# A change to a kernel

A Trainium2 kernel in raw Bass. Each change is traced through the code before it is run; then its result is given, and at the end why.

## The inputs

From the reference program:

~~~python
D_MODEL = 1024
BATCH = 1
SEQ = 256
DEPTH = 2
N_MEM = 256
N_A_LAYERS = DEPTH // 2
N_B_LAYERS = DEPTH - N_A_LAYERS
QBLOCK = 128
TOK_HEADS = 12
HEAD_DIM = 64
MEM_HEADS = 4
MEM_HEAD_DIM = 64
TOK_WIDTH = TOK_HEADS * HEAD_DIM
MEM_WIDTH = MEM_HEADS * MEM_HEAD_DIM
MIX_WIDTH = TOK_WIDTH + MEM_WIDTH
MLA_Q_RANK = 256
MLA_KV_RANK = 128
MLA_NOPE = 64
MLA_ROPE = 32
MLA_V = HEAD_DIM
ROPE_THETA = 10000.0
MLA_IN = MLA_Q_RANK + MLA_KV_RANK + MLA_ROPE + MEM_WIDTH
NSA_GROUPS = 2
NSA_HPG = TOK_HEADS // NSA_GROUPS
NSA_BRANCHES = 3
CMP_LEN = 32
CMP_STRIDE = 16
CMP_HIDDEN = 256
SEL_LEN = 64
SEL_TOPK = 16
WINDOW = 512
NSA_IN = TOK_WIDTH + TOK_HEADS * NSA_BRANCHES + MEM_WIDTH
NSA_KV = NSA_BRANCHES * 2 * NSA_GROUPS * HEAD_DIM
D_FF = 2816
DN_ALPHA = (2 * DEPTH) ** 0.25
DN_BETA = (8 * DEPTH) ** -0.25
LN_EPS = 1e-5
RMS_EPS = 1e-6
NEG = -1e30
FORCE_BONUS = 1e4
N_MIXERS = 2
N_A_LAYERS_2 = (DEPTH + N_MIXERS - 1) // N_MIXERS
N_B_LAYERS_2 = DEPTH // N_MIXERS
def setup_inputs(seed=0):
    out = dict(first_inputs(seed))
    for name, value in second_inputs(seed + 1).items():
        if name != "x":
            out[name + "_2"] = value
    return out
def setup_inputs(seed=0):
    import zlib
    import numpy as np
    out = dict(_drawn_inputs(seed))
    spreads = {}
    factors = {'mla_q_norm_g': 8.0,
     'mla_kv_norm_g': 8.0,
     'cmp_pos': 3.388,
     'cmp_b1': 8.0,
     'norm_g_2': 3.07,
     'hg_norm_g_2': 8.0,
     'lru_b_a_2': 50.492,
     'lru_b_x_2': 36.223,
     'final_g_2': 8.694,
     'lru_conv_b_2': 3.328}
    for name, (base, spread) in spreads.items():
        noise = np.random.default_rng([zlib.crc32(name.encode()), seed]).standard_normal(out[name].shape)
        drawn = base * np.exp(spread * noise) if base else spread * noise
        out[name] = __import__('jax').numpy.asarray(drawn.astype(out[name].dtype))
    for name, factor in factors.items():
        out[name] = (out[name] * factor).astype(out[name].dtype)
    return out
~~~

## The kernel

This version passes the check below. Parts that the changes do not touch are left out, as marked.

~~~python
import math
from contextlib import ExitStack
import numpy as np
import concourse.bass as bass
from concourse import mybir
F32 = mybir.dt.float32
U32 = mybir.dt.uint32
BF16 = mybir.dt.bfloat16
R32 = mybir.dt.float32r
ALU = mybir.AluOpType
ACT = mybir.ActivationFunctionType
AXIS = mybir.AxisListType
P = 128
T = 256
DM = 1024
KC = DM // P
TT = T // P
DEPTH = 2
D_FF = 2816
FT = D_FF // P
HEADS, HD = 12, 64
MEM_HEADS = 4
Q_RANK, KV_RANK, ROPE = 256, 128, 32
GROUPS, HPG = 2, 6
CMP_LEN, CMP_STRIDE, CMP_HIDDEN = 32, 16, 256
N_CMP = (T - CMP_LEN) // CMP_STRIDE + 1
# ... lines 27 to 30 left out
PEER_HEADS, NKEYS, TOPK = 8, 128, 16
# ... lines 32 to 36 left out
PIECE = 2048
SLOTS = 6
HALF = PIECE // 2
TILE_SLOTS = 6
Q_TILES = 2 * PEER_HEADS
U_TILES = Q_TILES
V_TILES = Q_TILES + NKEYS
LAYER_TILES = Q_TILES + 2 * NKEYS
N_TILES = DEPTH * LAYER_TILES
AHEAD = 3
GROUP = 4
N_GROUPS = T // GROUP
# ... lines 49 to 55 stand in the diff
    at = 0
    for part, n in STREAM:
        if part == name:
            return at
        at += n
    raise KeyError(name)
PIECES_BEFORE = [piece_base("lru_in"), N_PIECES]
# ... lines 63 to 72 left out
CONSTS, N_CONSTS = columns([("identity", P), ("mean", P), ("iota", P), ("ones", P), ("eps", 2)])
# ... lines 74 to 76 left out
CMP_PITCH = 16
# ... lines 78 to 83 left out
ADA_TILES = 12 * KC
ADA_STAGES = 3
ADA_PER_STAGE = ADA_TILES // ADA_STAGES
# ... lines 87 to 99 left out
    def add(self, instruction):
        instruction.then_inc(self.sem, 1)
        self.n += 1
        return self.n
    def wait(self, n=None):
        self.engine.wait_ge(self.sem, self.n if n is None else n)
def build(nc, stream, tiles_in, keys_in, ada_in, c_in, xT_in, rows_in, tables_in, final_in, params_in, consts_in, attn_in,
          masks_in, out):
    ctx = ExitStack()
    with ctx:
# ... lines 110 to 112 left out
        def S(name):
            if name not in semaphores:
                semaphores[name] = ctx.enter_context(nc.semaphore(name))
            return semaphores[name]
        ring = sb("ring", [P, SLOTS, PIECE])
# ... lines 118 to 136 left out
        identity = consts[:, CONSTS["identity"]:CONSTS["identity"] + P]
# ... lines 138 to 157 left out
            def take(self, *shape):
                at = self.at
                self.at += math.prod(shape)
                assert self.at <= self.end, (self.at, self.end)
                return carve(at, *shape, memory=self.memory)
# ... lines 163 to 169 left out
        LATE = NKEYS * T - 2 * KC * T
# ... lines 171 to 173 left out
        table = carve(LATE + KC * T, 2, DM)
# ... lines 175 to 187 left out
        tile_high = dense.take(AHEAD, HALF)
# ... lines 189 to 192 left out
        rows = Place(gate_rows_at, SLOTS * PIECE, ring_words)
# ... lines 194 to 201 left out
        ksel, kwin = shared_k[:, 0, :, :], shared_k[:, 1, :, :]
# ... lines 203 to 225 left out
        cmp_s = a.take(TT, HEADS * N_CMP)
# ... lines 227 to 232 left out
        c_row = ada.take(DM)
        ada_w = ada.take(2, DM)
        ada_prod = ada.take(2, DM)
        b = Place(ada.at, NKEYS // 2 * T)
        z2 = b.take(2 * GROUPS, T)
# ... lines 238 to 243 stand in the diff
        Y = [ctx.enter_context(nc.psum_tensor(f"gather{i}", [P, 512], F32)) for i in range(4)]
        B = [ctx.enter_context(nc.psum_tensor(f"turn{i}", [P, 512], F32)) for i in range(4)]
        piece_loaded = [S(f"piece_loaded{i}") for i in range(SLOTS)]
        piece_done = S("piece_done")
        tile_loaded = [S(f"tile_loaded{i}") for i in range(TILE_SLOTS)]
        tile_done = S("tile_done")
        def mm(out, lhsT, rhs, start, stop):
            return nc.tensor.matmul(out, lhsT, rhs, start=start, stop=stop, skip_group_check=True)
        def arrive(pe, q, turns=0):
            pe.wait_ge(piece_loaded[q % SLOTS], 16 * (q // SLOTS + 1) + 16 * turns)
        def slot(q, *shape):
            v = ring[:, q % SLOTS, :]
            if len(shape) == 2:
                return v[:, 0:shape[0] * shape[1]].rearrange("p (a b) -> p a b", b=shape[1])
            return v[:, 0:math.prod(shape)].rearrange("p (a b c) -> p a b c", b=shape[1], c=shape[2])
        def split_mm(out, q, i, b, k, high, low, start, stop):
            wh = w_high[:, 2 * (i % 2) + b, k * P:(k + 1) * P].bitcast(R32)
            wl = ring_low[:, q % SLOTS, b * HALF + k * P:b * HALF + (k + 1) * P].bitcast(R32)
            xh, xl = high.bitcast(R32), low.bitcast(R32)
            mm(out, wh, xh, start, False)
            mm(out, wh, xl, False, False)
            return mm(out, wl, xh, False, stop)
        def part_base(stage):
            return 2 * FFN_PIECES * stage
        def tile_slot(t):
            return t % LAYER_TILES % TILE_SLOTS
# ... lines 270 to 278 stand in the diff
            wl = tile_words(t, ring_low)[:, cols].bitcast(R32)
            xh, xl = high.bitcast(R32), low.bitcast(R32)
            mm(out, wh, xh, start, False)
            mm(out, wh, xl, False, False)
            return mm(out, wl, xh, False, stop)
        def project_pair(q, bank, src, ready=None):
            w = slot(q, 2, KC, P)
            for f in range(2):
                for k in range(KC):
                    if f == 0 and ready is not None:
                        ready(k)
                    last = mm(bank[:, f * T:(f + 1) * T], w[:, f, k, :], src[:, k, :], k == 0, k == KC - 1)
            return last
        def turn_home(tt, k):
            bank = B[3] if tt == 1 and k < 2 else Y[2 * tt + k // 4]
# ... lines 294 to 311 left out
        def _(sp):
            def load(q, s):
                sp.dma_start(ring[:, s, :], stream[q]).then_inc(piece_loaded[s], 16)
            sp.dma_start(hT[:, :, :], xT_in).then_inc(S("x_loaded"), 16)
            load(0, 0)
            load(1, 1)
            sp.wait_ge(S("x_loaded"), 16)
            for q in range(2, SLOTS):
                load(q, q)
            rounds = PIECES_BEFORE[0] // SLOTS
            with sp.Fori(1, rounds) as i:
                for s in range(SLOTS):
                    sp.wait_ge(piece_done, i * SLOTS + (s + 1 - SLOTS))
                    load(i * SLOTS + s, s)
            for q in range(rounds * SLOTS, PIECES_BEFORE[0]):
                sp.wait_ge(piece_done, q - SLOTS + 1)
                load(q, q % SLOTS)
            def load_tile(t, turns=0):
                sp.dma_start(tile_words(t), tiles_in[t + TILE_SLOTS * turns])\
                    .then_inc(tile_loaded[tile_slot(t)], 16)
            def experts(l):
# ... lines 333 to 341 stand in the diff
                loops = (LAYER_TILES - TILE_SLOTS) // TILE_SLOTS
                with sp.Fori(0, loops) as i:
                    for s in range(TILE_SLOTS):
                        t = t0 + TILE_SLOTS + s
                        sp.wait_ge(tile_done, i * TILE_SLOTS + (t - TILE_SLOTS + 1))
                        load_tile(t, i)
                for t in range(t0 + (loops + 1) * TILE_SLOTS, t0 + LAYER_TILES):
                    sp.wait_ge(tile_done, t - TILE_SLOTS + 1)
                    load_tile(t)
            experts(0)
            sp.wait_ge(tile_done, LAYER_TILES)
            for q in range(*PIECES_BEFORE):
                sp.wait_ge(piece_done, q - SLOTS + 1)
                load(q, q % SLOTS)
            experts(1)
            for n in range(4):
                tt, half = n // 2, slice(n % 2 * 512, (n % 2 + 1) * 512)
                sp.wait_ge(S("output_ready"), n + 1)
                sp.dma_start(out[:, tt, half], out_rows[:, tt, half]).then_inc(S("output_stored"), 16)
            sp.wait_ge(S("output_stored"), 16 * 4)
# ... lines 362 to 450 left out
        def _(pe):
# ... lines 452 to 459 left out
            def normed(i):
                e = turned(i)
                def ready(k):
                    pe.wait_ge(*first_tile(e, k))
                    pe.wait_ge(S(("input_v", "input_s")[k // 4]), KC // 2 * e + k % 4 + 1)
# ... lines 465 to 471 left out
            def ffn(m):
                q0 = piece_base(f"ffn{m}")
                t0 = FT * m
# ... lines 475 to 485 left out
                def up_first():
                    for f in range(2):
                        half(0, f, 0)
                    for k in range(KC):
                        pe.wait_ge(S("source_ready"), KC * m + k + 1)
# ... lines 491 to 512 left out
                def down_last():
                    for tt in range(TT):
                        for b in range(2):
                            for i, n, tile in ((31, 2, t0 + 18), (32, 0, t0 + 20)):
# ... lines 517 to 522 left out
                                    if tt == 1 and b == 1:
                                        last.then_inc(*((S("half_used"), 1) if j == 0 else (piece_done, 1)))
                            if 2 * tt + b < 3:
                                last.then_inc(S("bank_summed"), 1)
# ... lines 527 to 533 stand in the diff
                    down(4, 0, t0 + 4 * b, turns, first=first)
                    up(5, 0, turns)
                    up(6, 1, turns)
                    down(7, 2, t0 + 4 * b + 2, turns)
                body(0, 0, True)
                with pe.Fori(1, 4) as b:
# ... lines 540 to 542 left out
                down(28, 0, t0 + 16)
# ... lines 544 to 546 left out
            def mixer_out(m):
                q0 = piece_base(f"out{m}")
# ... lines 549 to 581 left out
            def attend(m):
# ... lines 583 to 597 left out
                def compressed_sum(h):
                    if h == 0:
                        pe.wait_ge(S("cmpT_ready"), 2)
                    half, rows = HD * (h % 2), slice(2 * CMP_PITCH * (h % 4), 2 * CMP_PITCH * (h % 4 + 1))
                    return mm(Y[h // 2 % 4][half:half + HD, 0:T], vcmp[rows, h // HPG, :],
                              probs_cT[rows, h // 4, :], False, True)
                for n in range(len(us) + 4):
# ... lines 605 to 611 left out
                    if n < len(us):
# ... lines 613 to 619 left out
                        for r, (q, k) in enumerate(u["scores"]):
                            dst = B[n % 2][:, r * w:(r + 1) * w] if len(u["scores"]) == 2 else two_rows(B[n % 2], w)
# ... lines 622 to 638 left out
                    if n >= 4:
# ... lines 640 to 642 left out
                        if u["opens"] and u["pair"] >= 4:
                            pe.wait_ge(S("mix_ready"), PAIRS * m + u["pair"] - 3)
                        acc = Y[u["pair"] % 4]
                        per_row = u["w"] // P
                        for r, half in enumerate(u["halves"]):
                            first = u["kind"] == "mla" or (r == 0 and u["tt"] != 1)
                            for s, v in enumerate(u["v"][r]):
                                at, tt = (r * per_row + s) * P, u["tts"][r]
                                last = mm(acc[half:half + HD, tt * P:(tt + 1) * P], v, probsT[:, j % 3, at:at + P],
# ... lines 652 to 654 left out
                        last.then_inc(S("head_done"), 1)
            def ready_for(m, kind):
                if kind == "mla":
# ... lines 658 to 664 stand in the diff
                    arrive(pe, q0 + i)
                    project_pair(q0 + i, B[i], hT, normed(0) if i == 0 else None).then_inc(piece_done, 1)
                pe.wait_ge(S("latent_squares"), 1)
                for k in range(2):
                    mm(B[3][:, 0:T], mean_mat, c_sq[:, k, :], k == 0, k == 1)
                mm(B[3][:, T:2 * T], mean_mat, c_sq[:, 2, :], True, True).then_inc(S("latent_sums"), 1)
                mem_kv(0, 0, 4 * KC)
                q0 = piece_base("mla_up")
# ... lines 673 to 675 left out
                for i in range(6):
                    bank = B[i % 4]
# ... lines 678 to 689 left out
                for i in range(6):
# ... lines 691 to 694 left out
                    for f in range(2):
                        last = mm(B[n % 4][0:HD, f * T:(f + 1) * T], wk[:, 2 * i + f, :], c_n[:, 2, :],
# ... lines 697 to 699 left out
                wv = slot(q0 + 2, 2, HEADS * HD // 2)
                for i in range(4):
                    n = 12 + i
                    pe.wait_ge(S("heads_s"), n - 3)
                    last = mm(B[n % 4][:, 0:384], c_n[:, 2, i // 2 * P:(i // 2 + 1) * P], wv[:, i % 2, :],
                              True, True)
# ... lines 706 to 732 stand in the diff
                for k in range(2):
                    mm(Y[1][:, 0:GROUPS * N_CMP], w[:, k, :], cmp_hid[:, k, :], k == 0, k == 1)
                for g in range(GROUPS):
                    for k in range(2):
                        last = mm(Y[2][:, g * HD:(g + 1) * HD], cmp_hid_v[:, k, g, :],
                                  w[:, 2, k * HD:(k + 1) * HD], k == 0, k == 1)
                last.then_inc(piece_done, 1)
            def nsa_projections():
                q0 = piece_base("nsa_in")
# ... lines 742 to 745 left out
                w = slot(q0 + 4, KC, HEADS * 3)
# ... lines 747 to 751 left out
            def hgrn():
# ... lines 753 to 792 left out
                for b4 in range(4):
                    pe.wait_ge(S("hg_far"), b4 + 1)
                    for j in range(4):
                        hc = 4 * b4 + j
                        h, c = hc // 2, hc % 2
                        dst = B[b4][:, j * P:(j + 1) * P]
# ... lines 799 to 829 left out
            def lru():
# ... lines 831 to 837 left out
                def gates(i):
                    arrive(pe, q0 + GATE_PIECES[i])
                    w = slot(q0 + GATE_PIECES[i], 8, 2, P)
                    for f in range(8):
                        n = 4 * i + f // 2
                        bank = B[n % 4]
# ... lines 844 to 867 left out
            def peer(l):
                t0 = LAYER_TILES * l
# ... lines 870 to 889 left out
                def project_first():
                    pe.wait_ge(S("tile_low"), t0 + 2)
                    for k in range(KC):
                        pe.wait_ge(S("source_ready"), KC * (4 + l) + k + 1)
# ... lines 894 to 996 left out
            pe.wait_ge(S("nsa_q_ready"), 4)
# ... lines 998 to 1010 left out
        def _(act):
            def run(out, in_, func, **kw):
                return nc.scalar.activation(out, in_, func, **kw)
# ... lines 1014 to 1072 left out
            def source_high(norm, src_high=src_high):
                def chunk(k):
                    if norm is not None:
                        e = turned(norm)
                        act.wait_ge(*first_tile(e, k))
                        act.wait_ge(S(("input_v", "input_s")[k // 4]), KC // 2 * e + k % 4 + 1)
                    run(src_high[:, k, :].bitcast(R32), hT[:, k, :], ACT.Copy).then_inc(S("source_high"), 1)
# ... lines 1080 to 1085 left out
            def weight_high(q, i, b, turns=0):
                if b == 0:
                    arrive(act, q, turns)
                run(w_high[:, 2 * (i % 2) + b, :].bitcast(R32), ring[:, q % SLOTS, b * HALF:(b + 1) * HALF],
                    ACT.Copy).then_inc(S("high_ready"), 1)
            def first_weights(m):
                q0 = piece_base(f"ffn{m}")
                for i in range(2):
                    for b in range(2):
                        weight_high(q0 + i, i, b)
            def ffn(m):
                q0 = piece_base(f"ffn{m}")
                def ada_sum(i, turns):
# ... lines 1099 to 1101 left out
                    run(prod, prod, ACT.Copy, accum_out=mod[:, bass.ds(tile, 1)]).then_inc(S("ada_summed"), 1)
# ... lines 1103 to 1122 left out
                if m == 0:
                    for dst, src in ((params[:, :], params_in), (consts[:, :], consts_in),
                                     (attn[:, :], attn_in), (masks[:, :], masks_in)):
                        act.dma_start(dst, src).then_inc(S("loaded"), 16)
# ... lines 1127 to 1131 left out
            def mem_keys(m):
                act.wait_ge(piece_done, piece_base(f"mem{m}") + 1)
                run(k_mem[:, :, :], Y[1][:, :], ACT.Copy).then_inc(S("mem_ready"), 1)
            def mem_values(m):
                act.wait_ge(piece_done, piece_base(f"mem{m}") + 3)
                run(v_mem[:, :, :], Y[2][:, :], ACT.Copy).then_inc(S("mem_ready"), 1)
            def attend(m):
                us, u0 = UNITS[m], UNIT_BASE[m]
                last = len(us)
                pair = 0
                for n in range(last + 5):
                    if n < last:
# ... lines 1144 to 1146 left out
                        src = two_rows(B[n % 2] if u["kind"] == "mem" else biased[:, n % 2, :], w)
# ... lines 1148 to 1171 left out
                    if n >= 5 and us[n - 5]["closes"]:
                        act.wait_ge(S("head_done"), u0 + n - 4)
                        run(oT[:, pair, :], Y[pair % 4][:, 0:T], ACT.Copy).then_inc(S("mix_ready"), 1)
                        pair += 1
                assert pair == PAIRS
            def mla():
                q0 = piece_base("mla_in")
                act.wait_ge(piece_done, q0 + 3)
                run(q_mem[:, :, :], B[2][:, :], ACT.Copy, scale=HD ** -0.5).then_inc(S("q_mem_ready"), 1)
# ... lines 1181 to 1190 left out
                for i in range(6):
                    act.wait_ge(*heads_filled(i))
                    run(qh[0:HD, 2 * i:2 * i + 2, :], B[i % 4][0:HD, :], ACT.Copy, scale=scale)\
                        .then_inc(S("heads_s"), 1)
                for i in range(6):
                    act.wait_ge(*heads_filled(i + 6))
                    run(kh[0:HD, 2 * i:2 * i + 2, :], B[(6 + i) % 4][0:HD, :], ACT.Copy)\
                        .then_inc(S("heads_s"), 1)
                for i in range(4):
                    act.wait_ge(*heads_filled(i + 12))
# ... lines 1201 to 1214 stand in the diff
                        src = src.rearrange("p (g n) -> p g n", n=N_CMP).unsqueeze(2)\
# ... lines 1216 to 1222 stand in the diff
                act.wait_ge(piece_done, q0 + 5)
                run(vsw[:, :, :], Y[0][:, :], ACT.Copy).then_inc(S("shared_s"), 1)
                act.wait_ge(piece_done, q0 + 6)
                for r in range(2):
                    rows, cols = slice(r * HD, (r + 1) * HD), slice(r * CMP_PITCH, r * CMP_PITCH + N_CMP)
                    run(kcmp[rows, :, cols], Y[1][rows, 0:GROUPS * N_CMP].rearrange("p (g n) -> p g n", n=N_CMP),
                        ACT.Copy).then_inc(S("shared_s"), 1)
                run(vcmp[:, :, :], Y[2][:, 0:GROUPS * HD], ACT.Copy).then_inc(S("shared_s"), 1)
            def nsa():
                act.wait_ge(S("lb_shifted"), 1)
                run(lb_t[:, 1, :], lb_t[:, 0, :], ACT.Exp).then_inc(S("lb_exp"), 1)
                q0 = piece_base("nsa_in")
                for i in range(4):
                    act.wait_ge(piece_done, q0 + i + 1)
                    dst = qh[:, 2 * i:2 * i + 2, :] if i < 3 else q_mem[:, :, :]
                    run(dst, B[i][:, :], ACT.Copy, scale=HD ** -0.5).then_inc(S("nsa_q_ready"), 1)
# ... lines 1239 to 1242 left out
            def hgrn():
                q0 = piece_base("hg_in")
                def take(i):
                    act.wait_ge(piece_done, q0 + i + 1)
                    dst, func = ((hg_bf, ACT.Sigmoid), (hg_bb, ACT.Sigmoid), (hg_q, ACT.Copy))[i // 4]
                    b4 = i % 4
                    run(dst[:, 4 * b4:4 * b4 + 4, :], B[b4][:, :], func).then_inc(S("hg_taken"), 1)
# ... lines 1250 to 1283 left out
                for b4 in range(4):
                    act.wait_ge(S("hg_level"), 33 + b4)
                    run(hg_far[:, 4 * b4:4 * b4 + 4, :], Y[b4][:, :], ACT.Copy).then_inc(S("hg_far"), 1)
# ... lines 1287 to 1292 left out
                for b4 in range(4):
                    act.wait_ge(S("hg_o_sums"), b4 + 1)
                    run(hg_std[:, 4 * b4:4 * b4 + 4, :], Y[b4][:, :], ACT.Sqrt, bias=eps[:, 1:2],
                        scale=float(DM / P)).then_inc(S("hg_o_std"), 1)
                take_gate_rows(0)
            def lru():
# ... lines 1299 to 1313 left out
                def gates(i):
                    for j in range(4):
# ... lines 1316 to 1320 left out
                        dst = (lru_r, lru_i)[i % 2][i // 2]
# ... lines 1322 to 1353 left out
            def peer(l):
                t0 = LAYER_TILES * l
# ... lines 1356 to 1358 left out
                def high(t, turns=0):
                    act.wait_ge(tile_loaded[tile_slot(t)], 16 * tile_turn(t) + 32 * turns)
                    run(tile_high[:, t % AHEAD, :].bitcast(R32), tile_words(t), ACT.Copy)\
                        .then_inc(S("tile_high"), 1)
                def done(t, turns=0):
# ... lines 1364 to 1375 left out
                def late(j):
# ... lines 1377 to 1390 left out
                    high(t + AHEAD)
                def hidden_high(n, turns=0):
                    run(expert_high[:, n % 4, :].bitcast(R32), slots[:, n + 12 * turns, :], ACT.Copy)\
                        .then_inc(S("expert_high"), 1)
                def down(n, turns=0):
                    if n + AHEAD >= NKEYS:
                        return
                    done(v0 + n, turns)
                    if n + AHEAD < NKEYS:
# ... lines 1400 to 1406 stand in the diff
                act.wait_ge(piece_done, PIECES_BEFORE[l])
                high(t0 + 2)
                for h in range(8):
                    for f in range(2):
                        t = t0 + 2 * h + f
                        done(t)
                        if f == 1:
                            run(peer_qT[:, 2 * h:2 * h + 2, :], B[h % 4][:, :], ACT.Copy)\
                                .then_inc(S("peer_q_ready"), 1)
                        high(t + AHEAD)
# ... lines 1417 to 1419 left out
                with act.Fori(0, 4) as i:
                    for n in range(12):
                        early(n, i)
                for n in range(48, BEFORE):
# ... lines 1424 to 1427 left out
                    if n == BEFORE - 3:
                        for j in range(3):
                            act.wait_ge(S("choices_turned"), 3 * l + j + 1)
                            run(keyed[:, j, :], Y[j][:, 0:T], ACT.Copy).then_inc(S("keyed_ready"), 1)
# ... lines 1432 to 1471 left out
        def _(dve):
# ... lines 1473 to 1480 left out
            def evacuate(i, after=None):
                for k in range(4):
                    dve.wait_ge(S("rows_turned"), turn_count(turned(i), 1, k))
                    V.tensor_scalar(hT[:, k, P:T], turn_home(1, k), gain_of(i, k), offset_of(i, k), ALU.mult, ALU.add)\
                        .then_inc(S("input_v"), 1)
# ... lines 1486 to 1492 left out
            def layer_stat(i, tt, b, ready):
                dve.wait_ge(*ready[2 * tt + b])
                if b == 0:
                    dve.wait_ge(*((S("rows_loaded"), 16) if i == 0 else (S("x_updated"), TT * (i - 1) + tt + 1)))
# ... lines 1497 to 1552 left out
            def layer_and_rms_norm(ready):
                def rows(tt):
                    layer_inverse(5, tt)
                    dve.wait_ge(S("table_loaded"), 16 * LAYER_NORMS)
                    for b in range(2):
# ... lines 1558 to 1561 left out
                        V.scalar_tensor_tensor(x_rows[:, tt, half(b)], n_rows[:, tt, half(b)], inverse[:, tt:tt + 1],
                                               table[:, 1, half(b)], ALU.mult, ALU.add).then_inc(S("x_ready"), 1)
# ... lines 1564 to 1588 left out
            def source_low(stage, src_high=src_high, src_low=src_low):
                def chunk(k):
                    dve.wait_ge(S("source_high"), KC * stage + k + 1)
                    V.tensor_tensor(src_low[:, k, :].bitcast(R32), hT[:, k, :], src_high[:, k, :],
                                    ALU.subtract).then_inc(S("source_ready"), 1)
# ... lines 1594 to 1599 left out
            def first_weights(m):
                for i in range(2):
                    for b in range(2):
                        weight_low(m, piece_base(f"ffn{m}") + i, i, b)
# ... lines 1604 to 1630 left out
            def mla():
# ... lines 1632 to 1654 left out
                for i in range(6):
                    bank = B[i % 4][:, :].rearrange("p (a t) -> p a t", t=T)
# ... lines 1657 to 1663 left out
            def attend(m):
# ... lines 1665 to 1667 left out
                def compressed_shift():
                    dve.wait_ge(S("cmp_filled"), 1)
                    src = Y[3][:, 0:TT * HEADS * CMP_PITCH].rearrange("p (h n) -> p h n", n=CMP_PITCH)[:, :, 0:N_CMP]
# ... lines 1671 to 1692 left out
                for n in range(len(us) + 1):
                    if n < len(us):
# ... lines 1695 to 1697 left out
                        src = two_rows(B[n % 2], w)
                        if u["slope"] is not None:
# ... lines 1700 to 1703 left out
                            src = with_bias
# ... lines 1705 to 1722 left out
                                ins = V.tensor_scalar(p, p, inv, u["gates"][r], ALU.mult, ALU.mult)
                        ins.then_inc(S("probs_scaled"), 1)
                    if m == 1 and n == 2:
# ... lines 1726 to 1747 stand in the diff
                for s in range(TT):
                    g = gate_t[:, s, 0:3 * HEADS:3]
                    at = ATTN["cmp_valid"] + s
                    last = V.tensor_scalar(g, g, attn[:, at:at + 1], None, ALU.mult)
                last.then_inc(S("gates_ready"), 1)
# ... lines 1753 to 1773 left out
            def hgrn():
# ... lines 1775 to 1817 left out
                def merge(li):
                    for b4 in range(4):
                        dve.wait_ge(S("hg_level"), 4 * li + b4 + 1)
                        dst = hg_near[:, 4 * b4:4 * b4 + 4, :]
                        src = B[b4][:, :].rearrange("p (a t) -> p a t", t=P)
# ... lines 1823 to 1869 left out
            def lru():
# ... lines 1871 to 1891 left out
                for pair in range(KC // 2):
                    dve.wait_ge(S("lru_taken"), pair + 1)
                    for j in range(CONV_W):
                        for k in (2 * pair, 2 * pair + 1):
                            src = conv_in[:, k, j:j + T]
# ... lines 1897 to 1901 left out
                            chain.wait(chain.n - 1 if j < CONV_W - 1 or k == 2 * pair else chain.n)
# ... lines 1903 to 1936 left out
                    dve.wait_ge(S("tile_high"), t + 1 + 12 * turns)
# ... lines 1938 to 1958 left out
            def peer(l):
                t0 = LAYER_TILES * l
# ... lines 1961 to 1996 left out
                for j in range(2):
                    for tt in range(TT):
# ... lines 1999 to 2001 left out
                        dst = match[:, :, :, :]
# ... lines 2003 to 2119 left out
        def _(pool):
            def load(m, i, b, turns=0):
                pool.dma_start(ada_w[:, b, :], ada_in[ADA_PER_STAGE * m + i + 2 * turns])\
                    .then_inc(S(f"ada_loaded{b}"), 16)
            def tile(m, i, more, turns=0):
                count = ADA_PER_STAGE * m + i + 2 * turns
                pool.wait_ge(S(f"ada_loaded{i % 2}"), 16 * (ADA_PER_STAGE * m // 2 + i // 2 + 1) + 16 * turns)
                if m > 0 or i >= 2:
                    pool.wait_ge(S("ada_summed"), count - 1)
                nc.gpsimd.tensor_tensor(ada_prod[:, i % 2, :], ada_w[:, i % 2, :], c_row, ALU.mult)\
                    .then_inc(S("ada_products"), 1)
# ... lines 2131 to 2148 stand in the diff
                else:
                    pool.wait_ge(S("x_loaded"), 16)
                pool.dma_start(c_row, c_in).then_inc(S("c_loaded"), 16)
                load(m, 0, 0)
                load(m, 1, 1)
# ... lines 2154 to 2168 stand in the diff
            for d in range(2):
                pool.wait_ge(S("lru_taken"), 5 + 16 * (d + 1))
                nc.gpsimd.tensor_tensor(lru_i[d][:, :, :], lru_i[d][:, :, :], conv[:, :, :], ALU.mult)\
                    .then_inc(S("lru_inputs"), 1)
            pool.wait_ge(S("expert_hidden"), NKEYS + 16)
            pool.dma_start(final_row, final_in).then_inc(S("final_loaded"), 16)
def constants():
    consts = np.zeros((P, N_CONSTS), np.float32)
    consts[:, CONSTS["identity"]:CONSTS["identity"] + P] = np.eye(P)
    consts[:, CONSTS["mean"]:CONSTS["mean"] + P] = 1.0 / DM
# ... lines 2179 to 2208 left out
def tiles(w):
    rows, cols = w.shape
    return w.reshape(rows // P, P, cols // P, P).transpose(2, 1, 0, 3)
def pieces_of(w):
    t = tiles(w)
    n = t.shape[0] // 2
    return t.reshape(n, 2, P, KC, P).transpose(0, 2, 1, 3, 4).reshape(n, P, PIECE)
# ... lines 2216 to 2222 left out
def lay_out(i):
    stream = np.zeros((N_PIECES, P, PIECE), np.float32)
    def put(name, pieces):
        q = piece_base(name)
        for n, a in enumerate(pieces):
            stream[q + n] = a.reshape(P, PIECE)
# ... lines 2229 to 2241 left out
    kr_swapped = np.concatenate([kr[:, ROPE // 2:], kr[:, :ROPE // 2]], 1)
    put("mla_in", pieces_of(np.concatenate([w[:, :latent], kr, kr, kr, kr_swapped, w[:, latent + ROPE:]], 1)))
    uq = i["mla_w_uq"][0].reshape(2, P, HEADS, HD + ROPE)
    swapped = np.concatenate([uq[..., HD + ROPE // 2:], uq[..., HD:HD + ROPE // 2]], -1)
    uq = np.concatenate([uq, swapped], -1).transpose(1, 2, 0, 3)
    ukv = i["mla_w_ukv"][0].reshape(P, HEADS, 2 * HD)
    put("mla_up", [uq[:, :8],
                   padded(np.concatenate([uq[:, 8:].reshape(P, -1), ukv[..., :HD].reshape(P, -1)], 1)),
                   padded(ukv[..., HD:])])
    def rows_of(w):
        return list(w.reshape(4, 2, P, DM).transpose(0, 2, 1, 3))
    mem = moving(i["mem"][0].T)
    for l in range(DEPTH):
        w = i["w_mem_kv"][l]
# ... lines 2256 to 2266 stand in the diff
                                       w2[1].reshape(P, -1)], 1))])
    w = i["nsa_w_in"][0]
    n_tok, n_gate = HEADS * HD, 3 * HEADS
    put("nsa_in", list(pieces_of(np.concatenate([w[:, :n_tok], w[:, n_tok + n_gate:]], 1)))
        + [padded(moving(w[:, n_tok:n_tok + n_gate]))])
    w = i["hg_w_in_2"][0].reshape(DM, 5, DM)
    put("hg_in", [x for part in (1, 2, 0) for x in pieces_of(w[:, part])]
        + [moving(w[:, 3, n * T:(n + 1) * T]) for n in range(4)] + list(pieces_of(w[:, 4])))
    put("hg_out", rows_of(i["hg_w_out_2"][0]))
    projections = pieces_of(i["lru_w_in_2"][0])
    put("lru_in", projections[:5])
# ... lines 2278 to 2329 left out
~~~

## The check

Each version is built for the chip and then run in the instruction-level simulator with its race detector on. The run must end, and the outputs must be finite and agree with the reference within bounds. A version can fail by a data race, a semaphore race, a deadlock, NaN or inf, wrong values, a read of memory that it has not written, or a refusal by the build. The simulator fills memory that was never written with NaN and refuses most reads of bytes that still belong to an earlier tile. The race detector takes semaphore waits and drains, with what follows from them, as order. Queue order serves between TensorE's matmuls and transposes, except in the row-tile case below; on another engine it does not order a compute instruction's write after an earlier compute instruction's read, whatever the distance. It also counts as data races, when nothing orders them, two engines on one PSUM bank and 32-partition quadrant, reads included; two matmuls from different row tiles of one tiling mode into one bank and quadrant; and two Pool instructions in which different Q7 cores both read or both write the same 16 partitions, the cores being counted from each operand's start partition. A wait on an engine's compute instruction covers its earlier compute instructions. Most reads of SBUF or PSUM bytes last written under another tensor's name are refused, padding included.

## Change 1, to the kernel above

~~~diff
--- before.py
+++ after.py
@@ -49,7 +49,7 @@
 BEFORE = NKEYS - N_GROUPS
 STREAM = (
     [("ffn0", 33), ("mla_in", 3), ("mem0", 3), ("mla_up", 3), ("out0", 4), ("ffn1", 33),
-     ("nsa_kv", 4), ("cmp", 6), ("ffn2", 33), ("nsa_in", 5), ("mem1", 3), ("out1", 4), ("ffn3", 33),
+     ("nsa_kv", 2), ("cmp", 6), ("ffn2", 33), ("nsa_in", 5), ("mem1", 3), ("out1", 4), ("ffn3", 33),
      ("hg_in", 20), ("hg_out", 4), ("lru_in", 5), ("lru_gates", 7), ("lru_out", 4)])
 N_PIECES = sum(n for _, n in STREAM)
 def piece_base(name):
@@ -238,6 +238,7 @@
         cmp_in = b.take(2, 16, GROUPS * N_CMP)
         cmp_hid = b.take(2, GROUPS * N_CMP)
         cmp_hid_v = b.take(2, GROUPS, P)
+        cmp_rows = b.take(2, T)
         peer_keys = carve(BEFORE * T - 16 * NKEYS, 16, NKEYS)
         def attn_const(name, n):
             return attn[:, ATTN[name]:ATTN[name] + n]
@@ -270,9 +271,13 @@
         def tile_turn(t):
             s = tile_slot(t)
             return t // LAYER_TILES * len(range(s, LAYER_TILES, TILE_SLOTS)) + t % LAYER_TILES // TILE_SLOTS + 1
+        def tile_home(t):
+            return (tile_slot(t) // 2 + t // LAYER_TILES) % (TILE_SLOTS // 2)
+        def last_piece(l, home):
+            end = PIECES_BEFORE[l]
+            return end - 1 - (end - 1 - home) % SLOTS
         def tile_words(t, memory=ring):
-            s = tile_slot(t)
-            return memory[:, s // 2, s % 2 * HALF:(s % 2 + 1) * HALF]
+            return memory[:, tile_home(t), t % 2 * HALF:(t % 2 + 1) * HALF]
         def tile_mm(out, t, k, high, low, start, stop):
             cols = slice(k * P, (k + 1) * P)
             wh = tile_high[:, t % AHEAD, cols].bitcast(R32)
@@ -333,9 +338,7 @@
                 t0 = LAYER_TILES * l
                 end = PIECES_BEFORE[l]
                 for t in range(t0, t0 + TILE_SLOTS):
-                    home = tile_slot(t) // 2
-                    last = end - 1 - (end - 1 - home) % SLOTS
-                    sp.wait_ge(piece_done, last + 1)
+                    sp.wait_ge(piece_done, last_piece(l, tile_home(t)) + 1)
                     load_tile(t)
                 sp.wait_ge(piece_done, end)
                 sp.dma_start(peer_keys[:, :, :], keys_in[l]).then_inc(S("keys_loaded"), 16)
@@ -527,7 +530,7 @@
                 up_first()
                 up(1, 1)
                 if m == 2:
-                    pe.wait_ge(S("shared_s"), 6)
+                    pe.wait_ge(S("shared_s"), 4)
                 def body(b, turns, first):
                     up(2, 2, turns)
                     up(3, 3, turns)
@@ -658,7 +661,7 @@
                     return [("heads_s", 16), ("heads_v", 6), ("rope_key_ready", 1), ("mem_ready", 2)]
                 if kind == "mem":
                     return [("mem_ready", 2 * (m + 1))]
-                return [("nsa_q_ready", 4), ("gates_ready", 1), ("shared_s", 6)]
+                return [("nsa_q_ready", 4), ("gates_ready", 1), ("shared_s", 4), ("shared_v", 8)]
             def mla_projections():
                 q0 = piece_base("mla_in")
                 for i in range(3):
@@ -706,27 +709,41 @@
                     last.then_inc(heads_filled(n)[0], 1)
             def shared_keys():
                 q0 = piece_base("nsa_kv")
-                for i in range(4):
+                for i in range(2):
                     arrive(pe, q0 + i)
                     project_pair(q0 + i, B[i], hT, normed(2) if i == 0 else None).then_inc(piece_done, 1)
                 q0 = piece_base("cmp")
-                pe.wait_ge(S("shared_s"), 2)
-                for i in range(4):
+                def hidden_rows(i):
+                    j = i // 2
                     arrive(pe, q0 + i)
+                    w = slot(q0 + i, 8, T)
                     if i % 2 == 0:
-                        pe.wait_ge(S("blocks_ready"), 16 * (i // 2 + 1))
-                    w = slot(q0 + i, 16, P)
-                    for r in range(16):
-                        last = mm(B[i][:, 0:GROUPS * N_CMP], w[:, r, :], cmp_in[:, i // 2, r, :],
-                                  r == 0, r == 15)
+                        pe.wait_ge(S("blocks_ready"), 16 * (j + 1))
+                    for r in range(8):
+                        last = mm(B[2 - 2 * j][0:GROUPS * N_CMP, 0:T], cmp_in[:, j, 8 * (i % 2) + r, :], w[:, r, :],
+                                  i % 2 == 0 and r == 0, i % 2 == 1 and r == 7)
                     last.then_inc(piece_done, 1)
+                def hidden_turn(j):
+                    pe.wait_ge(S("cmp_rows"), j + 1)
+                    n = GROUPS * N_CMP
+                    for k in range(2):
+                        last = nc.tensor.transpose((B[3], Y[3])[j][:, k * P:k * P + n],
+                                                   cmp_rows[0:n, j, k * P:(k + 1) * P], identity[0:n, 0:n])
+                    last.then_inc(S("cmp_rows_turned"), 1)
+                for i in range(3):
+                    hidden_rows(i)
+                hidden_turn(0)
+                hidden_rows(3)
                 arrive(pe, q0 + 4)
                 w = slot(q0 + 4, KC, T)
                 for s in range(TT):
                     for k in range(KC):
                         last = mm(Y[0][:, s * T:(s + 1) * T], hT[:, k, s * P:(s + 1) * P], w[:, k, :],
                                   k == 0, k == KC - 1)
+                    if s == 0:
+                        hidden_turn(1)
                 last.then_inc(piece_done, 1)
+                pe.wait_ge(S("shared_v"), 8)
                 arrive(pe, q0 + 5)
                 w = slot(q0 + 5, 3, P)
                 pe.wait_ge(S("cmp_hidden"), 4)
@@ -1201,14 +1218,17 @@
                     run(vh[:, i // 2, i % 2 * 384:(i % 2 + 1) * 384], B[i % 4][:, 0:384], ACT.Copy)\
                         .then_inc(S("heads_s"), 1)
             def shared():
-                q0 = piece_base("nsa_kv")
-                for i, dst in ((2, ksel), (3, kwin)):
-                    act.wait_ge(piece_done, q0 + i + 1)
-                    run(dst[:, :, :], B[i][:, :], ACT.Copy).then_inc(S("shared_s"), 1)
                 q0 = piece_base("cmp")
+                n = GROUPS * N_CMP
                 for i in range(4):
-                    act.wait_ge(piece_done, q0 + i + 1)
-                    dst, src = cmp_hid[:, i % 2, :], B[i][:, 0:GROUPS * N_CMP]
+                    j = i // 2
+                    if i % 2 == 0:
+                        act.wait_ge(piece_done, q0 + 2 * j + 2)
+                        run(cmp_rows[0:n, j, :], B[2 - 2 * j][0:n, 0:T], ACT.Copy).then_inc(S("cmp_rows"), 1)
+                        if j == 1:
+                            first_weights(2)
+                        act.wait_ge(S("cmp_rows_turned"), j + 1)
+                    dst, src = cmp_hid[:, i % 2, :], (B[3], Y[3])[j][:, i % 2 * P:i % 2 * P + n]
                     if i >= 2:
                         act.wait_ge(S("cmp_cleared"), 2)
                         dst = cmp_hid_v[:, i % 2, :, :].rearrange("p g (c n) -> p g c n", c=4)[:, :, :, 0:N_CMP]
@@ -1216,7 +1236,6 @@
                             .to_broadcast([P, GROUPS, 4, N_CMP])
                     run(dst, src, ACT.Gelu_apprx_tanh, bias=param("cmp_b1", i), scale=1.0)\
                         .then_inc(S("cmp_hidden"), 1)
-                first_weights(2)
                 source = source_high(2)
                 for k in range(KC):
                     source(k)
@@ -1400,7 +1419,7 @@
                         high(v0 + n + AHEAD, turns)
                     if n + 4 < NKEYS:
                         hidden_high(n + 4, turns)
-                act.wait_ge(piece_done, PIECES_BEFORE[l] - 1 - l)
+                act.wait_ge(piece_done, last_piece(l, TILE_SLOTS // 2) + 1)
                 for t in range(t0, t0 + 2):
                     high(t)
                 rms_norm(7 + 2 * l, source_high(7 + 2 * l, expert_src_high))
@@ -1726,22 +1745,28 @@
                         compressed_scale()
             def shared():
                 q0 = piece_base("nsa_kv")
-                for j in range(2):
-                    dve.wait_ge(piece_done, q0 + j + 1)
-                    bank = B[j][:, :].rearrange("p (a t) -> p a t", t=T)
-                    g = slice(2 * j, 2 * j + 2)
-                    chain.add(V.tensor_copy(z2[0:HD, g, :], bank[0:HD, :, :]))
-                    chain.add(V.tensor_copy(z2[HD:P, g, 0:T - 1], bank[HD:P, :, 1:T]))
                 V.memset(kcmp[:, :, :], 0.0).then_inc(S("cmp_cleared"), 1)
                 V.memset(cmp_hid_v[:, :, :, :], 0.0).then_inc(S("cmp_cleared"), 1)
-                chain.wait()
+                dve.wait_ge(piece_done, q0 + 1)
                 for j in range(2):
+                    raw = B[0][:, j * T:(j + 1) * T]
+                    for g in range(GROUPS):
+                        rows = slice(g * HD, (g + 1) * HD)
+                        chain.add(V.tensor_copy(z2[0:HD, 2 * j + g, :], raw[rows, :]))
+                        chain.add(V.tensor_copy(z2[HD:P, 2 * j + g, 0:T - 1], raw[rows, 1:T]))
+                    chain.wait()
                     for r in range(16):
                         end = 2 * r + CMP_STRIDE * (N_CMP - 1) + 1
                         V.tensor_scalar(cmp_in[:, j, r, :].rearrange("p (g n) -> p g n", n=N_CMP),
                                         z2[:, 2 * j:2 * j + 2, 2 * r:end:CMP_STRIDE],
                                         param("cmp_pos", 16 * j + r), None, ALU.add)\
                             .then_inc(S("blocks_ready"), 1)
+                dve.wait_ge(piece_done, q0 + 2)
+                for j, dst in enumerate((ksel, kwin)):
+                    for g in range(GROUPS):
+                        src = B[1][g * HD:(g + 1) * HD, j * T:(j + 1) * T]
+                        for r in range(2):
+                            V.tensor_copy(dst[r * HD:(r + 1) * HD, g, :], src).then_inc(S("shared_v"), 1)
             def nsa():
                 chain.add(V.memset(probs_c[:, :, :], 0.0))
                 dve.wait_ge(S("gates_raw"), 2)
@@ -2131,18 +2156,25 @@
                 if more:
                     pool.wait_ge(S("ada_products"), count + 1)
                     load(m, i + 2, i % 2, turns)
-            def update_rows(i):
-                pool.wait_ge(S("table_loaded"), 16 * (i + 1))
-                pool.wait_ge(*((S("input_v"), 4 * (i + 1)) if i not in (1, 4) else
-                               (S("source_ready"), KC * (1 if i == 1 else 3) + KC)))
-                for tt in range(TT):
+            def update_step(i, s):
+                tt = s // 2
+                if s == 0:
+                    pool.wait_ge(S("table_loaded"), 16 * (i + 1))
+                    pool.wait_ge(*((S("input_v"), 4 * (i + 1)) if i not in (1, 4) else
+                                   (S("source_ready"), KC * (1 if i == 1 else 3) + KC)))
+                if s % 2 == 0:
                     nc.gpsimd.tensor_tensor(x_rows[:, tt, :], n_rows[:, tt, :], table[:, 0, :], ALU.mult)\
                         .then_inc(S("x_scaled"), 1)
+                else:
                     pool.wait_ge(S("x_scaled"), TT * i + tt + 1)
                     nc.gpsimd.tensor_tensor(x_rows[:, tt, :], x_rows[:, tt, :], table[:, 1, :], ALU.add)\
                         .then_inc(S("x_updated"), 1)
-                pool.wait_ge(S("x_updated"), TT * (i + 1))
-                pool.dma_start(table[:, :, :], tables_in[i + 1]).then_inc(S("table_loaded"), 16)
+                if s == 3:
+                    pool.wait_ge(S("x_updated"), TT * (i + 1))
+                    pool.dma_start(table[:, :, :], tables_in[i + 1]).then_inc(S("table_loaded"), 16)
+            def update_rows(i):
+                for s in range(4):
+                    update_step(i, s)
             for m in range(ADA_STAGES):
                 if m > 0:
                     pool.wait_ge(S("high_ready"), part_base(m) + 1)
@@ -2154,15 +2186,21 @@
                 pool.wait_ge(S("c_ready"), m + 1)
                 for i in range(2):
                     tile(m, i, True)
-                with pool.Fori(0, ADA_PER_STAGE // 2 - 2) as b:
+                done = 0
+                if m == 1:
+                    for s in range(4):
+                        with pool.Fori(2 * s, 2 * s + 2) as b:
+                            for i in range(2, 4):
+                                tile(m, i, True, b)
+                        update_step(1, s)
+                    done = 8
+                with pool.Fori(done, ADA_PER_STAGE // 2 - 2) as b:
                     for i in range(2, 4):
                         tile(m, i, True, b)
                 for i in range(ADA_PER_STAGE - 2, ADA_PER_STAGE):
                     tile(m, i, False)
                 if m == 0:
                     pool.dma_start(table[:, :, :], tables_in[0]).then_inc(S("table_loaded"), 16)
-                if m == 1:
-                    update_rows(1)
                 update_rows((0, 2, 3)[m])
             update_rows(4)
             pool.wait_ge(S("conv_ready"), KC)
@@ -2256,11 +2294,10 @@
         put(f"mem{l}", [pieces_of(w[:, :T])[0], moving(w[:, T:]), mem])
         put(f"out{l}", rows_of(i["w_out"][l]))
     w = i["nsa_w_kv"].reshape(DM, 3, 2, GROUPS, HD)
-    def twice(x):
-        return np.concatenate([x, x], -1).reshape(DM, -1)
-    put("nsa_kv", [pieces_of(twice(x))[0] for x in (w[:, 0, 0], w[:, 0, 1], w[:, 1, 0], w[:, 2, 0])])
+    put("nsa_kv", [pieces_of(np.concatenate([w[:, a, b].reshape(DM, -1) for a, b in pair], 1))[0]
+                   for pair in (((0, 0), (0, 1)), ((1, 0), (2, 0)))])
     values = moving(np.concatenate([w[:, 1, 1].reshape(DM, -1), w[:, 2, 1].reshape(DM, -1)], 1))
-    w1 = i["cmp_w1"].reshape(2, 16, P, 2, P).transpose(0, 3, 2, 1, 4)
+    w1 = i["cmp_w1"].reshape(2, 2, 8, P, T).transpose(0, 1, 3, 2, 4)
     w2 = i["cmp_w2"].reshape(2, 2, P, HD).transpose(0, 2, 1, 3)
     put("cmp", [w1[0, 0], w1[0, 1], w1[1, 0], w1[1, 1], values,
                 padded(np.concatenate([np.concatenate([w2[0], w2[0]], -1).reshape(P, -1),
~~~

### Trace

1. Hunks in order.
 - STREAM: `nsa_kv` goes from 4 to 2 pieces, so later piece numbers fall by two.
 - A new SBUF buffer `cmp_rows` [P, 2, T].
 - `tile_home` and `last_piece`: the ring homes of expert tiles turn by one in layer 1; SP waits per home.
 - PE: `shared_s` 6 becomes 4, and `shared_v` 8 is new; `shared_keys` uses B[0..3] and Y[0..3].
 - ACT `shared`: row copies, turns, gelu, `first_weights(2)` moved earlier.
 - ACT `peer`: the first wait becomes `last_piece(l, TILE_SLOTS // 2) + 1`.
 - DVE `shared`: copies of B[0] and B[1] into `z2`, `ksel`, `kwin`.
 - Pool: `update_rows(1)` split into four steps inside stage 1.
 - Host: `nsa_kv` and `cmp_w1` laid out anew.

2. Piece numbers. `lru_in` now starts at 79+2+6+33+5+3+4+33+20+4 = 189, and N_PIECES = 189+16 = 205. SP's `rounds` = 31 covers pieces to 185; the tail loads 186..188. FFN bodies advance six pieces a trip, so the slot indices stay constant in them. These counts agree.

3. Does the home rotation break a tile slot? LAYER_TILES = 16+256 = 272, which is even, so `t % 2` equals the parity of `tile_slot(t)`. In layer 0, homes 0, 1, 2 wait for pieces 186, 187, 188. In layer 1, t=272,273 go to home 1 (last piece 204-5 = 199), 274,275 to home 2 (200), 276,277 to home 0 (204). SP's waits are 200, 201 and 205, rising. A tile six later has the same home, and `tile_done` still guards it. Ring loads are sound.

4. Host layout. The first pair gives f=0 keys and f=1 values, each with group g on rows 64g..64g+63, as `raw[rows, :]` expects. The second gives ksel and kwin in the two halves of B[1]. `w1` per piece is [P, 8, T], matching `slot(q0 + i, 8, T)` and row block `8 * (i % 2) + r`. The largest `z2` column read is 30+16·14 = 254, and the copy fills 0..254 in the upper half. The values hold.

5. Bank B[0]: hidden_rows(2) writes B[2-2]. It waits `blocks_ready` 32, whose increment comes from DVE instructions after a chain wait on all B[0] reads of j=1. Ordered. B[2] is read by ACT after `piece_done` q0+2. hidden_turn(0) writes B[3] after `cmp_rows` 1; `normed(2)` earlier waited for every chunk's evacuation from B[3] and Y[2..3]. Each transpose has 30 rows from partition 0, one row tile, fp32 out, with an fp32 identity. ACT's gelu reads B[3] and Y[3] after `cmp_rows_turned`. PE passes `cmp_hidden` 4 and `shared_v` 8 before ffn2, so those banks and B[1] are free by then. `shared_v` counts 2·2·2 = 8, and `shared_s` 1+2+1 = 4. These waits close the bank question.

6. Could `first_weights(2)` deadlock ACT? ffn2 starts at 87, so pieces 87 and 88 need `piece_done` 82 and 83. ACT has just waited for 85 (81+4), and PE needs nothing of ACT for the loads. DVE's matching `weight_low` follows its shared work, which waits only on PE's two projections. No cycle appears.

7. Pool stage 1: ADA_PER_STAGE = 32, so the loop has 14 trips. Fori(0,2), (2,4), (4,6), (6,8), then (8,14): all 14 are run once, with unchanged wait values. `update_step` for s=0..3 keeps the `x_scaled` values 3 and 4, and the table DMA waits `x_updated` 4. `source_ready` 16 is produced ahead of the ffn1 body. This closes.

8. The space of `cmp_rows` is 512 words in `b`; the limit is asserted and the lines that would sum it are left out. Its writer is ACT rows 0..29, and the transposes read only those rows, so no unwritten byte is read.

9. ACT's first wait in `peer`. The old value was `PIECES_BEFORE[l] - 1 - l`: 190 in layer 0 and 205 in layer 1. The new value is 183+1 = 184 in layer 0, and in layer 1 204-(204-3)%6 = 201, so 202. What does it protect? `high(t)` writes `tile_high[:, t % AHEAD, :]`, three halves of 1024 words from `dense`. The line that places `dense` is left out. The new wait itself names ring home 3, and in the old layer 0 the two waits were 190 (slot 3's last piece was 189) and 191 for the third tile (slot 4's was 190). That fits tile_high[0..1] in slot 3 and tile_high[2] in the first half of slot 4.

10. Run layer 1. t0 = 272, and 272 % 3 = 2, so the first `high(t0)` writes tile_high[2], in slot 4; 273 writes index 0 and 274 index 1. Slot 4's last piece is 202 (202 % 6 = 4), which is the second piece of `lru_out` (201..204). To be behind PE's reads of it, ACT needs `piece_done` 203. It has 202. Does `tile_loaded` for 272 help? SP issued that load after `piece_done` 200 only. The stronger wait, `PIECES_BEFORE[l]` before `high(t0 + 2)`, comes after both writes. In the old version 205 covered slot 4.

11. Layer 0: t0 = 0, so indices 0 and 1 sit in slot 3, last piece 183, wait 184: sound. Index 2 waits 189. Only layer 1 has the shifted first index. Whether a left-out ACT line at the end of `lru` waits for `lru_out` is not printed; the RMS norm that consumes its result comes after these two `high` calls.

12. Weighing: the attention, Pool and host changes close on printed waits. The weak place is ACT's write of tile_high[2] in layer 1 at `piece_done` 202 while PE may still read piece 202 in ring slot 4. The forecast is a data race there, with the unseen placement of `dense` as the main doubt.

Verdict before the run: it fails with a data race (chance of passing: 36 in 100).

### Result

The version failed with a data race.

~~~text
RaceCondition: Single-core race (core 0)
WRITE(dense_53) without proper synchronization with prior op READ(ring) which is PE instruction #12214, but this WRITE is only synchronized with PE instructions through #12213.
Prior Instruction I-8489 :  PE Matmult wait:S[lru_mixed]>=2 out=[dt.float32@gather0_set:[[512, 128], [1, 512]]] in=[dt.float32@ring_set+8192:[[12288, 128], [1, 512]], dt.float32@arena_set+14880:[[32768, 128], [1, 128]]] start_tensor_calc=False stop_tensor_calc=False tile_size=(128, 128) tile_position=(0, 0) 
Current Instruction I-13337 : ACT Activation wait:S[tile_loaded0]>=752 out=[dt.float32r@dense_53_set+2048:[[5120, 128], [1, 1024]]] in=[dt.float32@ring_set+2048:[[12288, 128], [1, 1024]], 0, 1, 0] func=ActivationFunctionType.Copy  update:S[tile_high]++1
  Fi
~~~

## Trying a fix

Step 10 found this fault. The WRITE at `dense_53_set+2048` is `tile_high[2]`; `tile_loaded0` 752 is 16·47, tile 272. The READ at `ring_set+8192` is slot 4, piece 202. ACT waited for 202; a repair must wait for each early tile's own home, hence 203.

~~~diff
--- before.py
+++ after.py
@@ -1420,5 +1420,5 @@
                     if n + 4 < NKEYS:
                         hidden_high(n + 4, turns)
-                act.wait_ge(piece_done, last_piece(l, TILE_SLOTS // 2) + 1)
+                act.wait_ge(piece_done, max(last_piece(l, TILE_SLOTS // 2 + t % AHEAD // 2) for t in range(t0, t0 + 2)) + 1)
                 for t in range(t0, t0 + 2):
                     high(t)
~~~

Layer 0 keeps 184. In layer 1, tile 272 gives home 4 and piece 202, and tile 273 gives home 3 and piece 201, so ACT waits for 203, behind the reported read. The kernel before the change waited for 205 of 207 pieces, the same point two pieces from the end, so no new deadlock is expected. The remaining risk is a hidden race on `ring_low`, whose layer 1 homes turned and whose placement is left out. Chance of passing: 82 in 100.

The patched version passed the check.

The passing run confirms that 203 is enough in layer 1 and that no race on `ring_low` shows; it was not run on a chip. "each early tile's own home" is false as a reason for 203: `tile_home` is 1 for tiles 272 and 273, and that home's last piece, 199, would give a wait for 200. The patch asks for the ring slots under the parts of `tile_high` that are written, 4 for tile 272 and 3 for tile 273. The patch cures the fault and gives up one piece of ACT's lead in layer 1, with layer 0 left at 184. No other printed place needs it.

## Why change 1 failed

A wait before a write must cover the last reader of the slot written, and the slot follows from `t % AHEAD`, not from the layer's first tile being index 0. The removed `PIECES_BEFORE[l] - 1 - l` reached far enough in both layers. A chip could be harmed too: the Trainium skill's architecture page calls unsynchronised access by independent engines a real hazard, and PE could read copied words of query tile 272 instead of `lru_out` weights.

The trace in hindsight. The forecast was right, and steps 9 and 10 decided it; both hold. Step 9 inferred the left-out placement of `dense` from the old waits, and the message's offsets bear the inference out. Step 11's doubt, a left-out ACT wait after `lru_out`, is settled: none ordered the write behind the read.

To carry over. When a wait is narrowed to the last user of one ring slot, compute for each layer which slots the following writes really reach, since a rotating index such as `t % AHEAD` need not start at 0 in every layer.
